# Gated convolution and memory attention trunk with normed residual output

A Trainium2 kernel in raw Bass, and a series of changes to it. Each change is traced through the code, then its result is given.

The kernel runs 80 pairs of input projections in four macros of 20, then 16 output pairs of two 128-token tiles each. A pair is formed from seven block products on the tensor queue, with every operand split into a high and a low part, accumulated in `bank_a`, `bank_x` and `bank_b`; output pairs add the attention products M0 and M1. The scalar queue empties banks into `s1`, `p5` and `u2` and takes roots and exponentials, while the vector queue builds weights, adds, gates, and in `finish` scales each tile by `yrs` and `post_gain` and adds its `x_res` row. The sync queue loads operands, and the pool queue keeps intermediates in DRAM and loads `post_gain` and the residual rows. Semaphores such as `unit_done`, `c11_done`, `yrs_done` and `y_final` order the queues.

## The inputs

The reference program's inputs, by name, type and shape:

~~~text
x: float32 [1, 4096, 1024]
mem: float32 [1, 256, 1024]
pre_norm: float32 [1, 1024]
post_norm: float32 [1, 1024]
mem_norm: float32 [1, 1024]
w_mem_kv: float32 [1, 1024, 1024]
w_out: float32 [1, 1536, 1024]
w_in_a: float32 [1, 1024, 5120]
conv_a: float32 [1, 3, 1024]
w_in_b: float32 [0, 1024, 3584]
sinks_b: float32 [0, 16]
w_in_c: float32 [0, 1024, 5120]
relbias_c: float32 [0, 16, 257]
w_in_d: float32 [0, 1024, 5248]
mu_d: float32 [0, 3200]
w0_d: float32 [0, 1024]
w2_d: float32 [0, 64, 1024]
a0_d: float32 [0, 1024]
a2_d: float32 [0, 64, 1024]
kk_d: float32 [0, 1024]
ka_d: float32 [0, 1024]
rk_d: float32 [0, 1024]
lnw_d: float32 [0, 1024]
lnb_d: float32 [0, 1024]
~~~

## The kernel

This version passes the check below. Parts that the changes do not touch are left out, as marked.

~~~python
from contextlib import ExitStack
import concourse.bass as bass
from concourse import mybir
P = 128
D = 1024
SEQ = 4096
T = 512
NT = SEQ // T
SUB = T // P
KT = D // P
HK = KT // 2
CONV = 3
HALO = CONV - 1
MH = 4
HD = 128
NM = 256
MT = NM // P
BR = D + MH * HD
BT = BR // P
HALF = 512
EPS = 1e-6
SCALE = HD ** -0.5
MACROS = NT // 2
PAIRS = 20
PRODUCTS = 7
ALL_PAIRS = MACROS * PAIRS
UNITS0 = PAIRS * PRODUCTS
KINDS = ["m", "m"] + ["c", "u", "b", "g"] * 4 + ["q", "q"]
FIRST_C, FIRST_Q = 2, 18
LAST_ROWS = list(range(18, PAIRS)) + list(range(18))
R1, R5, R6, R3, R7, R2, R4, M0, M1 = range(PRODUCTS + 2)
SLOTS = 4
CHUNKS = 6
UNIT = 2 * HALF
X_AFTER = {2: 0, 3: 2, 4: 1, 5: 3}
OUT = MACROS
OUT_PAIRS = NT * SUB // 2
LAST_PAIR = ALL_PAIRS + OUT_PAIRS - 1
OUT_ORDER = [R1, R5, R6, R3, R7, R2, R4, M0, M1]
OUT_STEPS = [(ALL_PAIRS + j, r) for j in range(OUT_PAIRS) for r in OUT_ORDER]
OUT_X_AT = {122: 0, 123: 1, 124: 3, 125: 2}
OUT_RAW_AT = 127
KV_BLOCKS = 2 * MH
KV_AT = [17 + 2 * b for b in range(KV_BLOCKS)]
HEADS = NT * MH
SCORE_AT = [33 + 80 * n // (HEADS - 1) for n in range(HEADS)]
TURN_AT = [s + 3 for s in SCORE_AT]
WEIGH_AT = [s + 4 for s in SCORE_AT]
UNIT_OF = {}
KV_UNIT = {}
for _p in range(ALL_PAIRS):
    for _r in range(PRODUCTS):
        UNIT_OF[_p, _r] = len(UNIT_OF) + len(KV_UNIT)
        _s = (_p - (MACROS - 1) * PAIRS) * PRODUCTS + _r
        if _s in KV_AT:
            for _h in range(2):
                KV_UNIT[KV_AT.index(_s), _h] = len(UNIT_OF) + len(KV_UNIT)
FIRST_OUT = len(UNIT_OF) + len(KV_UNIT)
for _p, _r in OUT_STEPS:
    UNIT_OF[_p, _r] = len(UNIT_OF) + len(KV_UNIT)
ALL_UNITS = len(UNIT_OF) + len(KV_UNIT)
BUILT = {u: n for n, u in enumerate(sorted([u for (p, r), u in UNIT_OF.items() if p < PAIRS or p >= ALL_PAIRS]
                                           + list(KV_UNIT.values())))}
LOADS = {}
# ... lines 65 to 68 left out
PLACE, TIMES, WAS = {}, {}, {}
for _p in list(range(PAIRS)) + list(range(ALL_PAIRS, ALL_PAIRS + OUT_PAIRS)):
    for _x in (X11, X21, X22, X12) if _p < PAIRS else (X11, X21, X22, X12, G0, G1):
        if _p < PAIRS:
# ... lines 73 to 81 left out
def row_of(p):
    return p % PAIRS if p < (MACROS - 1) * PAIRS else LAST_ROWS[p % PAIRS]
def kind_of(p):
    return KINDS[row_of(p)] if p < ALL_PAIRS else "y"
def count(kinds, p):
    return sum(kind_of(n) in kinds for n in range(p))
def built_pair(p):
    return p if p < PAIRS else PAIRS + p - ALL_PAIRS
def trunk(nc, x, x_t, mem, in_gains, post_g, conv, w_in, w_kv, w_conv, w_mem, out):
    f32 = mybir.dt.float32
    f32r = mybir.dt.float32r
    ALU = mybir.AluOpType
    ACT = mybir.ActivationFunctionType
    AX = mybir.AxisListType
    with ExitStack() as ctx:
        base = -(-nc.sbuf_base // 64) * 64
        KB = 1024
        def at(name, offset, shape, dt=f32):
            return nc.alloc_sbuf_tensor_at(name, [P] + list(shape), dt, offset=base + offset)
        def sem(name):
            return ctx.enter_context(nc.semaphore(name))
# ... lines 103 to 106 left out
        X_AT = 140 * KB
        x_in = at("x_in", X_AT, [2, KT, T])
        Z_AT = 172 * KB
        zb = at("zb", Z_AT, [4, HALO + T])
        M_AT = Z_AT + 4 * (HALO + T) * 4
        mix = at("mix", M_AT, [4, T])
        U_AT = M_AT + 8 * KB
# ... lines 114 to 117 left out
        Q_AT = U_AT + 8 * KB
# ... lines 119 to 121 left out
        S_AT = Q_AT + 6 * KB
        st_w = at("st_w", S_AT, [2, HALF])
        C_AT = S_AT + 4 * KB
# ... lines 125 to 160 left out
        XP = len(x_res)
        post_gain = at("post_gain", Q_AT + 2 * KB, [D])
        psum = ctx.enter_context(nc.psum_tensor("banks", [P, 8, HALF], f32))
# ... lines 164 to 175 left out
        w_split = nc.dram_tensor("w_split", [UNITS0, P, UNIT], f32, kind="Internal").ap()
        mem_kept = nc.dram_tensor("mem_kept", [NT * SUB, P, MH, P], f32, kind="Internal").ap()
        q_kept = nc.dram_tensor("q_kept", [MACROS, MH, 2, P, T], f32, kind="Internal").ap()
        m_kept = nc.dram_tensor("m_kept", [MACROS, MH, 2, P, T], f32, kind="Internal").ap()
        g_kept = nc.dram_tensor("g_kept", [NT * SUB, 2, P, HK, P], f32, kind="Internal").ap()
# ... lines 181 to 257 left out
        Y11, Y12 = x_in[:, 0, 0:HK, :], x_in[:, 1, 0:HK, :]
        Y21, Y22 = x_in[:, 0, HK:, :], x_in[:, 1, HK:, :]
        Y_OF = [Y11, Y12, Y12, Y22, Y11, Y21, Y21]
        WM_HI = [x_r[:, 0, 0:HK, :], x_r[:, 1, 0:HK, :]]
        WM_LO = [x_r[:, 0, HK:, :], x_r[:, 1, HK:, :]]
        def flat(ap):
            return ap.rearrange("p a b -> p (a b)")
        def sums_of(tile):
            return st if tile == 1 else acc
        def raw(p, x):
            return raws[:, PLACE[p, x], :]
        def raw_landed(eng, p, x):
            eng.wait_ge(raw_dma[PLACE[p, x]], 16 * TIMES[p, x])
        def raw_used(eng, p, x):
            if x in (X11, X21):
                eng.wait_ge(w_sum, sums_before(p, R7))
            else:
                eng.wait_ge(w_lo, BUILT[UNIT_OF[p, {X12: R2, X22: R4, G0: M0, G1: M1}[x]]] + 1)
        def done_with(p, r):
            if kind_of(p) != "y":
                return UNIT_OF[p, r]
            return UNIT_OF[p, {R3: M0, R7: R7, R2: M0, R4: M1}[r]]
        def mix_free(eng, p):
            if p == ALL_PAIRS:
                eng.wait_ge(g_kept_dma, 32 * 4 * MACROS)
            else:
                eng.wait_ge(y_final, 2 * (p - ALL_PAIRS))
        def unit_source(p, r):
            if r in (R1, R2, R4, M0, M1):
                return raw(p, {R1: X11, R2: X12, R4: X22, M0: G0, M1: G1}[r])
            return st_w[:, 0, :] if r in (R5, R3) else st_w[:, 1, :]
        TEMP = {R3: u2, R7: p5, R2: s1}
        OF = {R3: 1, R7: 3, R2: 0, R4: 2}
        ORDER = {R3: 1, R7: 2, R2: 3, R4: 4}
        def temp_free(eng, p, r):
            kind = kind_of(p)
            if kind in "qcy":
                eng.wait_ge({R3: c12_done, R7: c22_done, R2: c11_done}[r], p + 1)
            elif kind == "m":
                eng.wait_ge(silu_done, 4 * count("mg", p) + ORDER[r])
            else:
                eng.wait_ge({"u": z_done, "b": b_used, "g": gated}[kind], 4 * conv_group(p) + ORDER[r])
        def sums_before(p, r):
            return 4 * built_pair(p) + min(r, 4)
        def conv_group(p):
            return (p // PAIRS) * 4 + (row_of(p) - FIRST_C) // 4
        def added_before(tile):
            return (tile - 2) * (KT - 1)
        def zb_free(eng, p):
            m = p // PAIRS
            if kind_of(p) == "q":
                if row_of(p) > FIRST_Q:
                    eng.wait_ge(q_kept_dma, 16 * (2 * m + 1))
                elif m < MACROS - 1:
                    eng.wait_ge(tap0_done, 4 * 4 * (m + 1))
                    eng.wait_ge(halo_out, 2 * 4 * (m + 1))
                else:
                    eng.wait_ge(q_kept_dma, 16 * 2 * m)
            elif row_of(p) > FIRST_C:
                eng.wait_ge(tap0_done, 4 * conv_group(p))
                eng.wait_ge(halo_out, 2 * conv_group(p))
            elif m:
                eng.wait_ge(q_kept_dma, 16 * count("q", p))
        def normed_for(m, block):
            return 2 * KT * m + (("11", "12", "22", "21") if m == 0 else ("11", "21", "12", "22")).index(block) * HK + HK
        def prefetch_steps(m):
            return (45, 55, 58), (66, 76, 79)
        @block.sync
        def _(sp):
            def load_raw(p, x):
# ... lines 328 to 331 left out
                else:
                    sub = 2 * (p - ALL_PAIRS) + (x in (X21, X22, G1))
                    if x in (G0, G1):
                        for h in range(2):
                            sp.wait_ge(mem_kept_dma[h], 16 * MH // 2 * (sub // SUB + 1))
                        src = flat(mem_kept[sub])
                    else:
                        sp.wait_ge(g_kept_dma, 32 * 4 * (sub // (2 * SUB) + 1))
                        src = flat(g_kept[sub, 1 * (x in (X22, X12))])
                sp.dma_start(raw(p, x), src).then_inc(raw_dma[PLACE[p, x]], 16)
            def load_x(n, m):
                tile, half = n % 2, n // 2
                src = x_t[2 * m + tile] if m < MACROS else w_conv[tile]
                sp.dma_start(x_in[:, tile, half * HK:(half + 1) * HK, :],
                             src[:, half * HK:(half + 1) * HK, :]).then_inc(x_dma[n], 16)
            def load_unit(u, kept):
                slot = u % SLOTS
                sp.wait_ge(unit_done, u - SLOTS + 1)
                sp.dma_start(flat(slots[:, slot, :, :].bitcast(f32)), w_split[kept]).then_inc(slot_dma[slot], 16)
# ... lines 351 to 374 left out
            def load_kv(b):
                if b >= 2:
                    sp.wait_ge(w_lo, UNITS0 + 2 * (b - 1))
                sp.dma_start(flat(raw_kv[b % 2]), w_kv[b]).then_inc(kv_dma[b % 2], 16)
            def load_q(n):
                t, h = divmod(n, MH)
                if n >= 2:
                    sp.wait_ge(q_lo_done, n - 1)
                sp.wait_ge(q_kept_dma, 16 * 2 * (t // 2 + 1))
                sp.dma_start(q_raw[n % 2], q_kept[t // 2, h, t % 2]).then_inc(q_dma[n % 2], 16)
            def load_m(n):
                t, h = divmod(n, MH)
                if n >= 2:
                    sp.wait_ge(mem_gated, n - 1)
                else:
                    sp.wait_ge(w_lo, UNITS0 + 2 * KV_BLOCKS)
                sp.wait_ge(m_kept_dma, 16 * 2 * (t // 2 + 1))
                sp.dma_start(m_raw[n % 2], m_kept[t // 2, h, t % 2]).then_inc(m_dma[n % 2], 16)
# ... lines 393 to 437 left out
        def _(pool):
# ... lines 439 to 447 left out
            def kept_as(kept, m, f):
                return kept[m, 2 * f:2 * f + 2].rearrange("f t p n -> p (f t) n")
            def keep(p):
                m, i, kind = p // PAIRS, row_of(p), kind_of(p)
                if kind == "q":
                    pool.wait_ge(c12_done, p + 1)
                    pool.wait_ge(c22_done, p + 1)
                    pool.wait_ge(c11_done, p + 1)
                    pool.wait_ge(copied, count("qcy", p) + 1)
                    pool.dma_start(kept_as(q_kept, m, i - FIRST_Q), zb[:, :, HALO:]).then_inc(q_kept_dma, 16)
# ... lines 458 to 466 left out
            def keep_gated(n):
                t, h = divmod(n, MH)
                pool.wait_ge(mem_gated, n + 1)
                pool.dma_start(mem_kept[t * SUB:(t + 1) * SUB, :, h, :].rearrange("s p n -> p s n"),
                               gated_mem[:, n % 2, :].rearrange("p (s n) -> p s n", n=P)).then_inc(mem_kept_dma[n % 2], 16)
# ... lines 472 to 481 left out
            def load_residual(n):
                if n >= XP:
                    pool.wait_ge(out_dma[n % XP], 16 * (n // XP))
                pool.dma_start(x_res[n % XP], x[n * P:(n + 1) * P, :]).then_inc(x_res_dma[n % XP], 16)
            for h in range(2):
                pool.wait_ge(mem_kept_dma[h], 16 * HEADS // 2)
            pool.dma_start(post_gain[:], post_g).then_inc(post_dma, 16)
            pool.wait_ge(w_mem_lo, 1)
            load_residual(0)
# ... lines 491 to 496 left out
            for n in range(XP):
                pool.wait_ge(out_dma[n], 16 * len(range(n, NT * SUB, XP)))
        @block.scalar
        def _(act):
            def first_squares(tile, k):
                act.wait_ge(x_dma[tile + 2 * (k // HK)], 16)
                nc.scalar.activation(first_sq[:, tile, k:k + 2, :], x_in[:, tile, k:k + 2, :],
                                     ACT.Square).then_inc(first_sq_done, 1)
# ... lines 505 to 514 left out
            def root(tile, n=T):
                act.wait_ge(sums_done, tile + 1)
                sums = first_sums[tile] if tile < 2 else token_sums[:, 0:n]
                nc.scalar.activation(sums_of(tile)[:, 0:n], sums, ACT.Sqrt, scale=1.0 / D,
                                     bias=eps[:]).then_inc(sd_done, 1)
            def build_hi(u, src):
                slot = u % SLOTS
                if u >= SLOTS:
                    act.wait_ge(unit_done, u - SLOTS + 1)
                    if u < UNITS0:
                        act.wait_ge(slot_kept[slot], 16 * (u // SLOTS))
                nc.scalar.activation(slots[:, slot, 0, :], src, ACT.Copy).then_inc(w_hi, 1)
            def unit_hi(p, r):
                if r in (R1, R2, R4, M0, M1):
                    raw_landed(act, p, {R1: X11, R2: X12, R4: X22, M0: G0, M1: G1}[r])
                else:
                    act.wait_ge(w_sum, sums_before(p, r))
                build_hi(UNIT_OF[p, r], unit_source(p, r))
            def ahead(m, step):
                n = step + SLOTS
                if m == 0 and n < UNITS0:
                    unit_hi(n // PRODUCTS, n % PRODUCTS)
                elif m == MACROS - 1 and n >= UNITS0:
                    unit_hi(*OUT_STEPS[n - UNITS0])
                elif m == OUT and n < len(OUT_STEPS):
                    unit_hi(*OUT_STEPS[n])
            def kv_hi(b, half):
                act.wait_ge(kv_dma[b % 2], 16 * (b // 2 + 1))
                build_hi(KV_UNIT[b, half], raw_kv[b % 2][:, half, :])
            def operand_hi(m, r):
                if m:
                    act.wait_ge(unit_done, UNIT_OF[m * PAIRS - 1, r] + 1)
                if m == OUT and r in (R1, R3, R2):
                    act.wait_ge(x_dma[{R1: 0, R3: 3, R2: 2}[r]], 16 * (OUT + 1))
                elif r == R1:
                    act.wait_ge(normed, normed_for(m, "11"))
# ... lines 551 to 563 left out
            def evacuate(p, r):
                m, kind, a = p // PAIRS, kind_of(p), bank_a[p % 2]
                if r in (R1, R5, R6):
                    act.wait_ge(unit_done, UNIT_OF[p, r] + 1)
                if r == R4:
                    act.wait_ge(unit_done, done_with(p, R4) + 1)
# ... lines 570 to 573 left out
                elif r == R5:
                    if p:
                        temp_free(act, p - 1, R7)
                    nc.scalar.activation(p5[:], bank_x, ACT.Copy).then_inc(p5_done, 1)
                elif r == R6:
                    if p:
# ... lines 580 to 587 left out
                if kind in "mg" and r in (R3, R7, R2, R4):
# ... lines 589 to 598 left out
                    else:
                        act.wait_ge({R3: c12_done, R7: c22_done, R2: c11_done}[r], p + 1)
                        src = TEMP[r][:]
                        dst = src if kind == "g" else mix[:, OF[r], :]
# ... lines 603 to 616 left out
            def query(n):
                act.wait_ge(q_dma[n % 2], 16 * (n // 2 + 1))
                if n:
                    act.wait_ge(scores_done, n)
                nc.scalar.activation(q_hi[:], q_raw[n % 2], ACT.Copy).then_inc(q_hi_done, 1)
            def soften(n):
                act.wait_ge(nmax_done, n + 1)
                if n >= 2:
                    act.wait_ge(turned_done, n - 1)
                for s in range(SUB):
                    nc.scalar.activation(probs[:, n % 2, s, :], scores[:, s, :], ACT.Exp, scale=SCALE, bias=nmax[:, s:s + 1],
                                         accum_out=rsum[:, s:s + 1]).then_inc(exp_done, 1)
            def turned(n):
                act.wait_ge(turned_done, n + 1)
                if n:
                    act.wait_ge(pv_done, n)
                nc.scalar.activation(flat(pt_hi[:]), flat(probs_t), ACT.Copy).then_inc(pt_hi_done, 1)
# ... lines 634 to 644 left out
            def memory(p, r, step):
                if 6 <= step < 6 + KT // 2:
                    for k in (2 * (step - 6), 2 * (step - 6) + 1):
                        act.wait_ge(mem_dma, 16)
                        if k == 0:
                            act.wait_ge(normed, NT * KT)
                            nc.scalar.activation(acc[:, 0:NM], mem_in[:, k, :], ACT.Square).then_inc(sq_done, 1)
                        else:
                            if k > 2 or added_before(NT):
                                act.wait_ge(acc_done, added_before(NT) + max(k - 2, 0))
                            nc.scalar.activation(sqt[:, k % 2, 0:NM], mem_in[:, k, :], ACT.Square).then_inc(sq_done, 1)
                if step == 12:
                    root(NT, NM)
                if step == 15:
                    act.wait_ge(normed, NT * KT + KT)
                    nc.scalar.activation(mem_hi[:], mem_in[:], ACT.Copy).then_inc(mem_hi_done, 1)
                if step + 1 in KV_AT:
# ... lines 662 to 706 left out
            def norm_root(n):
# ... lines 708 to 710 left out
                if n % 2 == 0:
                    act.wait_ge(c12_done, p + 1)
                    act.wait_ge(c11_done, p + 1)
                else:
                    act.wait_ge(copied, count("qcy", p) + 1)
                    act.wait_ge(c22_full, p - ALL_PAIRS + 1)
                if n >= 2:
                    act.wait_ge(ysd_done, n - 1)
# ... lines 719 to 725 left out
            for n, (p, r) in enumerate(OUT_STEPS):
# ... lines 727 to 737 left out
                if n == 2:
                    act.wait_ge(w_mem_dma[0], 16)
                    act.wait_ge(hop_lo_done, OUT * PRODUCTS + R7 + 1)
                    nc.scalar.activation(WM_HI[0], w_raw[:], ACT.Copy).then_inc(w_mem_hi, 1)
                if n == 3:
# ... lines 743 to 747 left out
        def _(dve):
            def add_square(tile, k, n=T):
                dve.wait_ge(sq_done, (tile - 2) * KT + k + 1)
                if k > 1:
                    dve.wait_ge(acc_done, added_before(tile) + k - 1)
                dst = sums_of(tile)[:, 0:n]
                nc.vector.tensor_tensor(dst, sqt[:, k % 2, 0:n], dst, ALU.add).then_inc(acc_done, 1)
            def inverse(tile, n=T):
                dve.wait_ge(sd_done, tile + 1)
                dst = sums_of(tile)[:, 0:n]
                nc.vector.reciprocal(dst, dst).then_inc(rs_done, 1)
            def norm(tile, k):
                dve.wait_ge(rs_done, tile + 1)
                row = x_in[:, tile % 2, k, :]
                nc.vector.scalar_tensor_tensor(out=row, in0=row, scalar=gains[:, 0, k:k + 1], in1=sums_of(tile)[:],
                                               op0=ALU.mult, op1=ALU.mult).then_inc(normed, 1)
            def token_sum(m, n):
# ... lines 765 to 771 left out
                elif n == 1:
                    if m < OUT:
                        dve.wait_ge(normed, normed_for(m, "22"))
                    else:
                        dve.wait_ge(x_dma[3], 16 * (OUT + 1))
                    dve.wait_ge(hop_lo_done, m * PRODUCTS + R5 + 1)
                    dst, a, b = Y12, Y22, Y12
                elif n == 2:
# ... lines 780 to 785 left out
            def operand_lo(m, r):
                dve.wait_ge(hop_hi_done, m * PRODUCTS + r + 1)
                nc.vector.tensor_tensor(hop_lo[:, r, :, :], Y_OF[r], hop_hi[:, r, :, :].bitcast(f32),
                                        ALU.subtract).then_inc(hop_lo_done, 1)
            def weight_sum(p, r):
                if r == R5:
                    raw_landed(dve, p, X21)
                    raw_landed(dve, p, X22)
                    if p:
                        dve.wait_ge(w_lo, BUILT[UNIT_OF[PAIRS - 1 if p == ALL_PAIRS else p - 1, R3]] + 1)
                    args = st_w[:, 0, :], raw(p, X21), raw(p, X22), ALU.add
                elif r == R6:
                    raw_landed(dve, p, X11)
                    dve.wait_ge(w_sum, sums_before(p, R5))
                    args = st_w[:, 1, :], st_w[:, 0, :], raw(p, X11), ALU.subtract
                elif r == R3:
                    raw_landed(dve, p, X12)
                    dve.wait_ge(w_lo, BUILT[UNIT_OF[p, R5]] + 1)
                    dve.wait_ge(w_sum, sums_before(p, R6))
                    args = st_w[:, 0, :], raw(p, X12), st_w[:, 1, :], ALU.subtract
                else:
                    dve.wait_ge(w_lo, BUILT[UNIT_OF[p, R6]] + 1)
                    args = st_w[:, 1, :], raw(p, X11), raw(p, X21), ALU.subtract
                nc.vector.tensor_tensor(*args).then_inc(w_sum, 1)
            def split_lo(u, src):
                dve.wait_ge(w_hi, BUILT[u] + 1)
                slot = u % SLOTS
                nc.vector.tensor_tensor(slots[:, slot, 1, :], src, slots[:, slot, 0, :].bitcast(f32),
                                        ALU.subtract).then_inc(w_lo, 1)
            def build(p, r):
                if r + 1 in (R5, R6, R3, R7):
                    weight_sum(p, r + 1)
                split_lo(UNIT_OF[p, r], unit_source(p, r))
            def ahead(m, step):
                n = step + SLOTS
                if m == 0 and n < UNITS0:
                    build(n // PRODUCTS, n % PRODUCTS)
                elif m == MACROS - 1 and n >= UNITS0:
                    build(*OUT_STEPS[n - UNITS0])
                elif m == OUT and n < len(OUT_STEPS):
                    build(*OUT_STEPS[n])
            def kv_lo(b, half):
                split_lo(KV_UNIT[b, half], raw_kv[b % 2][:, half, :])
# ... lines 829 to 834 left out
                    cols = slice((b - MH) * HD, (b - MH + 1) * HD)
                    nc.vector.tensor_tensor(v_lo[:, :, cols], v_turned.rearrange("p (a d) -> p a d", a=MT),
                                            v_hi[:, :, cols].bitcast(f32), ALU.subtract).then_inc(kv_lo_done, 1)
            def add(p, r):
                kind = kind_of(p)
                dve.wait_ge(unit_done, done_with(p, r) + 1)
                if r == R3:
                    dve.wait_ge(u2_done, p + 1)
                    src, done = bank_x, c12_done
                elif r == R7:
                    dve.wait_ge(p5_done, p + 1)
                    src, done = bank_a[p % 2], c22_done
                else:
                    dve.wait_ge(s1_done, p + 1)
                    src, done = bank_b, c11_done
                dst = TEMP[r][:]
                if kind in "qc":
                    if r == R3:
                        zb_free(dve, p)
                    dst = zb[:, OF[r], HALO:]
                if kind == "y":
                    if r in (R3, R7):
                        mix_free(dve, p)
                    dst = mix[:, OF[r], :]
                nc.vector.tensor_tensor(dst, src, TEMP[r][:], ALU.add).then_inc(done, 1)
            def use(p, r):
                kind, n, group = kind_of(p), OF[r], conv_group(p)
                if r != R4:
                    src = TEMP[r][:]
                elif kind == "g":
                    src = st[:]
                else:
                    dve.wait_ge(unit_done, UNIT_OF[p, R4] + 1)
                    src = bank_a[p % 2]
                if kind == "g":
                    dve.wait_ge(silu_done, 4 * count("mg", p) + ORDER[r])
                    dve.wait_ge(b_used, 4 * group + ORDER[r])
                elif r != R4:
                    dve.wait_ge({R3: c12_done, R7: c22_done, R2: c11_done}[r], p + 1)
                if kind == "u":
                    dst, done = zb[:, n, HALO:], z_done
                    if r == R4:
                        dve.wait_ge(copied, count("qcy", p))
                else:
                    dst, done = mix[:, n, :], (b_used if kind == "b" else gated)
                    if kind == "b":
                        dve.wait_ge(tap0_done, 4 * group + n + 1)
                nc.vector.tensor_tensor(dst, src, dst, ALU.mult).then_inc(done, 1)
# ... lines 883 to 913 left out
            def query(n):
                dve.wait_ge(q_hi_done, n + 1)
                nc.vector.tensor_tensor(q_lo[:], q_raw[n % 2], q_hi[:].bitcast(f32), ALU.subtract).then_inc(q_lo_done, 1)
            def row_maxima(n):
                dve.wait_ge(scores_done, n + 1)
                if n:
                    dve.wait_ge(exp_done, n * SUB)
                nc.vector.tensor_reduce(rmax[:], scores, AX.X, ALU.max).then_inc(rmax_done, 1)
                dve.wait_ge(rmax_done, n + 1)
                nc.vector.tensor_scalar(nmax[:], rmax[:], -SCALE, None, ALU.mult).then_inc(nmax_done, 1)
            def soften(n):
                dve.wait_ge(exp_done, (n + 1) * SUB)
                nc.vector.reciprocal(rinv[:], rsum[:]).then_inc(rinv_done, 1)
                dve.wait_ge(rinv_done, n + 1)
                for s in range(SUB):
                    row = probs[:, n % 2, s, :]
                    nc.vector.tensor_scalar(row, row, rinv[:, s:s + 1], None, ALU.mult).then_inc(probs_done, 1)
            def turned(n):
                dve.wait_ge(pt_hi_done, n + 1)
                nc.vector.tensor_tensor(flat(pt_lo[:]), flat(probs_t), flat(pt_hi[:]).bitcast(f32),
                                        ALU.subtract).then_inc(pt_lo_done, 1)
            def gate(n):
                dve.wait_ge(pv_done, n + 1)
                dve.wait_ge(m_dma[n % 2], 16 * (n // 2 + 1))
                if n >= 2:
                    dve.wait_ge(mem_kept_dma[n % 2], 16 * (n // 2))
                nc.vector.tensor_tensor(gated_mem[:, n % 2, :], mem_o, m_raw[n % 2], ALU.mult).then_inc(mem_gated, 1)
# ... lines 941 to 956 left out
            def memory(p, r, step):
                if 7 <= step < 7 + KT // 2:
                    for k in (2 * (step - 7), 2 * (step - 7) + 1):
                        if k == 0:
                            continue
                        dve.wait_ge(sq_done, (NT - 2) * KT + k + 1)
                        if k > 1:
                            dve.wait_ge(acc_done, added_before(NT) + k - 1)
                        nc.vector.tensor_tensor(acc[:, 0:NM], sqt[:, k % 2, 0:NM], acc[:, 0:NM],
                                                ALU.add).then_inc(acc_done, 1)
                if step == 12:
                    inverse(NT, NM)
                if 13 <= step < 15:
                    dve.wait_ge(rs_done, NT + 1)
                    for k in range(HK * (step - 13), HK * (step - 13) + HK):
                        row = mem_in[:, k, :]
# ... lines 973 to 1010 left out
            for p in range(ALL_PAIRS):
                m, i = divmod(p, PAIRS)
                kind = kind_of(p)
                for r in range(PRODUCTS):
                    step = i * PRODUCTS + r
                    if m + 1 == MACROS:
# ... lines 1017 to 1020 left out
                        attention(step)
                    if r in (R3, R7, R2):
                        add(p, r)
                    if r == R1 and p and kind_of(p - 1) == "g":
                        use(p - 1, R4)
                    if kind in "ub":
                        if r in (R3, R7, R2, R4):
                            use(p, r)
                    if kind == "g" and r in (R7, R2, R4):
                        use(p, {R7: R3, R2: R7, R4: R2}[r])
                    if kind == "u" and r == R4:
                        convolve(p, 0)
                    if kind == "b" and r in (R1, R5, R6):
                        convolve(p, r - R1 + 1)
                    if m == 0 and step in (R5, R3, R2):
                        operand_lo(0, {R5: R7, R3: R2, R2: R4}[r])
                    if m == 0 and step == R6:
                        for k in range(HK, KT):
                            norm(0, k)
                    if m == 0 and step == R7:
                        token_sum(0, 3)
                    ahead(m, step)
                    if i == PAIRS - 1:
                        if r in (R5, R6, R7, R2, R4):
                            operand_lo(m + 1, {R5: R1, R6: R5, R7: R6, R2: R3, R4: R7}[r])
                        if r in (R6, R3):
                            token_sum(m + 1, {R6: 1, R3: 2}[r])
                    if m and step == R1:
                        operand_lo(m, R2)
                        token_sum(m, 3)
                    if m and step == R5:
                        operand_lo(m, R4)
                    if m + 1 < MACROS:
                        for half, (squares, sums, norms) in enumerate(prefetch_steps(m)):
                            tile = 2 * (m + 1) + half
                            if 0 < step - 1 - squares < KT:
                                add_square(tile, step - 1 - squares)
                            if step == sums + 2:
                                inverse(tile)
                            if 0 <= step - norms < KT:
                                norm(tile, step - norms)
                        if step == 92:
                            token_sum(m + 1, 0)
                    elif step == 130:
                        token_sum(OUT, 0)
                    if m + 1 == MACROS:
                        memory(p, r, step)
            def finish(n):
                one = slice(n % 2, n % 2 + 1)
                y, row = flat(mix[:, n % 2 * 2:n % 2 * 2 + 2, :]), x_res[n % XP]
                dve.wait_ge(ysd_done, n + 1)
                nc.vector.reciprocal(yrs[:, one], ysd[:, one]).then_inc(yrs_done, 1)
                dve.wait_ge(yrs_done, n + 1)
                if n == 0:
                    dve.wait_ge(post_dma, 16)
                nc.vector.scalar_tensor_tensor(out=y, in0=y, scalar=yrs[:, one], in1=post_gain[:],
                                               op0=ALU.mult, op1=ALU.mult).then_inc(y_scaled, 1)
                dve.wait_ge(x_res_dma[n % XP], 16 * (n // XP + 1))
                dve.wait_ge(y_scaled, n + 1)
                nc.vector.tensor_tensor(row, y, row, ALU.add).then_inc(y_final, 1)
            for n, (p, r) in enumerate(OUT_STEPS):
                j = p - ALL_PAIRS
                if n == 0:
                    use(ALL_PAIRS - 1, R4)
                if n and OUT_STEPS[n - 1][1] == M1:
                    finish(2 * (OUT_STEPS[n - 1][0] - ALL_PAIRS))
                if r == R5 and j:
                    finish(2 * j - 1)
                for output in (R3, R7, R2):
                    if UNIT_OF[p, r] == done_with(p, output):
                        add(p, output)
                if r == M1:
                    dve.wait_ge(unit_done, UNIT_OF[p, M1] + 1)
                    dve.wait_ge(c22_done, p + 1)
                    nc.vector.tensor_tensor(mix[:, 3, :], bank_m[p % 2], mix[:, 3, :], ALU.add).then_inc(c22_full, 1)
                if n == 0:
                    operand_lo(OUT, R2)
                    token_sum(OUT, 3)
                if n == 1:
                    operand_lo(OUT, R4)
                ahead(OUT, n)
                if n in (3, 4):
                    half = n - 3
                    dve.wait_ge(w_mem_hi, half + 1)
                    dve.wait_ge(hop_lo_done, (OUT + 1) * PRODUCTS)
                    nc.vector.tensor_tensor(WM_LO[half], (w_raw[:], Y22)[half], WM_HI[half].bitcast(f32),
                                            ALU.subtract).then_inc(w_mem_lo, 1)
            finish(NT * SUB - 2)
            finish(NT * SUB - 1)
        @block.tensor
        def _(pe):
            def product(dst, left, right, first, last):
                (a, b), (c, d) = left, right
                nc.tensor.matmul(dst, a, c, start=first, stop=False, skip_group_check=True)
                nc.tensor.matmul(dst, a, d, start=False, stop=False, skip_group_check=True)
                return nc.tensor.matmul(dst, b, c, start=False, stop=last, skip_group_check=True)
            def sum_first(tile):
                pe.wait_ge(first_added, (tile + 1) * HK)
                nc.tensor.matmul(first_sums[tile], ones[:], first_sq[:, tile, 0, :], start=True,
                                 stop=True).then_inc(sums_done, 1)
            def sum_tokens(tile, n=T):
                pe.wait_ge(acc_done, added_before(tile + 1))
                pe.wait_ge(sd_done, tile)
                nc.tensor.matmul(token_sums[:, 0:n], ones[:], sums_of(tile)[:, 0:n], start=True,
                                 stop=True).then_inc(sums_done, 1)
            def unit(u):
                return slots[:, u % SLOTS, 0, :], slots[:, u % SLOTS, 1, :]
            def unit_ready(u):
                if u in BUILT:
                    pe.wait_ge(w_lo, BUILT[u] + 1)
                else:
                    pe.wait_ge(slot_dma[u % SLOTS], 16 * LOADS[u])
# ... lines 1133 to 1140 left out
            def multiply(p, r):
                m, i = divmod(p, PAIRS)
                if p > ALL_PAIRS:
                    i = p
                dst = {R5: bank_x, R3: bank_x, R2: bank_b}.get(r, bank_a[p % 2])
                u = UNIT_OF[p, r]
                unit_ready(u)
                if i == 0:
                    pe.wait_ge(hop_lo_done, m * PRODUCTS + r + 1)
                if r == R1 and p >= 2:
                    bank_read(p - 2)
                elif r == R5 and p:
                    pe.wait_ge(c12_done, p)
                elif r == R6:
                    pe.wait_ge(s1_done, p + 1)
                elif r == R3:
                    pe.wait_ge(p5_done, p + 1)
                elif r == R7:
                    pe.wait_ge(u2_done, p + 1)
                elif r == R2 and p:
                    pe.wait_ge(c11_done, p)
                elif r == R4:
                    pe.wait_ge(c22_done, p + 1)
                starts = (R1, R5, R2)
                for k in range(HK):
                    w = [a[:, k * P:(k + 1) * P] for a in unit(u)]
                    op = product(dst, w, [a[:, r, k, :] for a in (hop_hi, hop_lo)], k == 0 and r in starts, k == HK - 1)
                op.then_inc(unit_done, 1)
            def keys_values(b):
                if b == 0:
                    pe.wait_ge(mem_lo_done, 1)
                elif b <= MH:
                    pe.wait_ge(kv_lo_done, b)
                else:
                    pe.wait_ge(v_copied, b - MH)
                for half in range(2):
                    u = KV_UNIT[b, half]
                    unit_ready(u)
                    for k in range(HK):
                        w = [a[:, k * P:(k + 1) * P] for a in unit(u)]
                        kk = half * HK + k
                        op = product(kv_out, w, [a[:, kk, :] for a in (mem_hi, mem_lo)], kk == 0, kk == KT - 1)
                    op.then_inc(unit_done, 1)
            def turn_values(b):
                pe.wait_ge(v_copied, b - MH + 1)
                if b > MH:
                    pe.wait_ge(kv_lo_done, b)
                for a in range(MT):
                    op = nc.tensor.transpose(v_turned[:, a * HD:(a + 1) * HD], v_t[:, a * P:(a + 1) * P], ident[:])
                op.then_inc(v_turned_done, 1)
            def score(n):
                h = n % MH
                pe.wait_ge(q_lo_done, n + 1)
                if n:
                    pe.wait_ge(exp_done, n * SUB)
                else:
                    pe.wait_ge(kv_lo_done, KV_BLOCKS)
                keys = [a[:, h, :] for a in (k_hi, k_lo)]
                for s in range(SUB):
                    op = product(scores[:, s, :], [a[:, s * P:(s + 1) * P] for a in (q_hi, q_lo)], keys, True, True)
                op.then_inc(scores_done, 1)
            def turn(n):
                pe.wait_ge(probs_done, (n + 1) * SUB)
                if n:
                    pe.wait_ge(mem_gated, n)
                for s in range(SUB):
                    for a in range(MT):
                        op = nc.tensor.transpose(probs_t[:, a, s * P:(s + 1) * P], probs[:, n % 2, s, a * P:(a + 1) * P], ident[:])
                op.then_inc(turned_done, 1)
            def weigh(n):
                h = n % MH
                pe.wait_ge(pt_lo_done, n + 1)
                for a in range(MT):
                    values = [u[:, a, h * HD:(h + 1) * HD] for u in (v_hi, v_lo)]
                    op = product(mem_o, values, [u[:, a, :] for u in (pt_hi, pt_lo)], a == 0, a == MT - 1)
                op.then_inc(pv_done, 1)
            def add_memory(p, r):
                unit_ready(UNIT_OF[p, r])
                first = p == ALL_PAIRS
                if r == M0:
                    outputs = [(1, bank_x, False), (0, bank_b, False)]
                else:
                    outputs = [(1, bank_m[p % 2], True), (0, bank_a[p % 2], False)]
                    if first:
                        pe.wait_ge(exp_done, HEADS * SUB)
                    if p - ALL_PAIRS >= 2:
                        pe.wait_ge(c22_full, p - ALL_PAIRS - 1)
                for half, dst, start in outputs:
                    if r == M1 and half == 0:
                        pe.wait_ge(c22_done, p + 1)
                    if first and r == M0:
                        pe.wait_ge(w_mem_lo, half + 1)
                    for k in range(MH):
                        g = [a[:, k * P:(k + 1) * P] for a in unit(UNIT_OF[p, r])]
                        w = [a[:, k, :] for a in (WM_HI[half], WM_LO[half])]
                        op = product(dst, g, w, start and k == 0, k == MH - 1)
                op.then_inc(unit_done, 1)
            pe.wait_ge(consts_set, 5)
            sum_first(0)
            sum_first(1)
            for p in range(ALL_PAIRS):
                m, i = divmod(p, PAIRS)
                for r in range(PRODUCTS):
# ... lines 1244 to 1249 left out
                    else:
                        if step == 11:
                            sum_tokens(NT, NM)
                        if step - 1 in KV_AT and KV_AT.index(step - 1) >= MH:
                            turn_values(KV_AT.index(step - 1))
# ... lines 1255 to 1261 left out
                        for n in range(HEADS):
                            if step == WEIGH_AT[n]:
                                weigh(n)
            for n, (p, r) in enumerate(OUT_STEPS):
                if r in (M0, M1):
                    add_memory(p, r)
                else:
                    multiply(p, r)
def kernel(**inputs):
# ... lines 1271 to 1277 left out
    def columns(w, col):
        return w[:, col:col + P].reshape(2, HK, P, P).transpose(2, 0, 1, 3).reshape(P, 2, HALF)
    def pair(col):
        first, second = columns(w_in, col), columns(w_in, col + P)
        return np.stack([first[:, 0], second[:, 0], second[:, 1], first[:, 1]])
    cols = [gate_col + D, gate_col + D + 2 * P]
# ... lines 1284 to 1300 left out
    for name, a in ins.items():
        arrays[f"in_{name}"] = np.ascontiguousarray(a)
        args.append(nc.dram_tensor(f"in_{name}", list(a.shape), mybir.dt.from_np(a.dtype), kind="ExternalInput").ap())
    out = nc.dram_tensor("out_x", [SEQ, D], mybir.dt.float32, kind="ExternalOutput").ap()
# ... lines 1305 to 1308 left out
~~~

## The check

Each version is built for the chip and then run in the instruction-level simulator with its race detector on. The run must end, and the outputs must be finite and agree with the reference within bounds. A version can fail by a data race (a PSUM bank conflict among them), a semaphore race, a deadlock, NaN or inf, wrong values, a read of memory that it has not written, or a refusal by the build. The simulator fills memory that was never written with NaN and refuses most reads of bytes that still belong to an earlier tile.

## Change 1, to the kernel above

~~~diff
--- before.py
+++ after.py
@@ -853,7 +853,7 @@
                         zb_free(dve, p)
                     dst = zb[:, OF[r], HALO:]
                 if kind == "y":
-                    if r in (R3, R7):
+                    if r == R3:
                         mix_free(dve, p)
                     dst = mix[:, OF[r], :]
                 nc.vector.tensor_tensor(dst, src, TEMP[r][:], ALU.add).then_inc(done, 1)
@@ -1071,8 +1071,6 @@
                 dve.wait_ge(ysd_done, n + 1)
                 nc.vector.reciprocal(yrs[:, one], ysd[:, one]).then_inc(yrs_done, 1)
                 dve.wait_ge(yrs_done, n + 1)
-                if n == 0:
-                    dve.wait_ge(post_dma, 16)
                 nc.vector.scalar_tensor_tensor(out=y, in0=y, scalar=yrs[:, one], in1=post_gain[:],
                                                op0=ALU.mult, op1=ALU.mult).then_inc(y_scaled, 1)
                 dve.wait_ge(x_res_dma[n % XP], 16 * (n // XP + 1))
@@ -1218,7 +1216,8 @@
                 unit_ready(UNIT_OF[p, r])
                 first = p == ALL_PAIRS
                 if r == M0:
-                    outputs = [(1, bank_x, False), (0, bank_b, False)]
+                    outputs = [(1, bank_x, False), (0, bank_b, not first)]
+                    pe.wait_ge(c11_done, p)
                 else:
                     outputs = [(1, bank_m[p % 2], True), (0, bank_a[p % 2], False)]
                     if first:
~~~

In `add`, the wait of `mix_free` stays only for R3, the `post_dma` wait leaves `finish`, and M0 starts `bank_b` after the first output pair, behind a `c11_done` wait. Two things are to be checked: whether R2's products are still in `bank_b` when `add` reads it, and whether `post_gain` and `mix[:, 3, :]` are ordered against their DMAs without the removed waits.

`OUT_ORDER` runs R2 before M0, and both write `bank_b`. From pair 81 on, `not first` makes M0's first matmul there a starting one, so R2's products are overwritten before `add(p, R2)`, which waits for M0, reads the bank. `c11_done >= p` orders only the previous pair's read. This fault surfaces only when outputs are compared.

Pair 79 is the sixteenth "g" pair, and `mix_free` for `ALL_PAIRS` waits for `g_kept_dma` at 32 * 4 * 4 = 512. `done_with` gives M0 for R3 but R7 for R7, so in pair 80 `add(p, R7)` stands ahead of `add(p, R3)` in the vector queue. It now waits only on `unit_done` and `p5_done`. `p5` is refilled behind `gated`, which counts multiplications, and the raw weights of pair 80's R products load behind `g_kept_dma` at 128. Neither covers 512, so `mix[:, 3, :]` is written while the last `g_kept` DMA may still read it.

`finish(0)` also reads `post_gain` without a `post_dma` wait, but it comes later, after M1.

Verdict: it fails with a data race.

Result: the version failed with a data race.

~~~text
RaceCondition: Single-core race (core 0)
WRITE(mix_55) without proper synchronization with prior op READ(mix_55) that updates g_kept_dma to 512, but this WRITE only waited on g_kept_dma >= 480. The prior op is SDMA packets on SWDGE queue 0 (qPoolDynamic) engines 0,1,2,3,4,5,6,7,8,9,10,11,12,13,14,15 (#81 on engine 0).
Prior Instruction I-2125 :  PL DMACopy out=[dt.float32@g_kept_set+3211648:[[512, 128], [131072, 8], [1, 128]]] in=[dt.float32@mix_55_set+1024:[[2048, 128], [128, 8], [1, 128]]] queue=qPoolDynamic mode=Copy oob_is_err=True cce_op=AluOpType.bypass single_packet=False ant_dge_precooked=False  update:S[g_kept_dma]+=16
[cut]
~~~

## Change 2, to the kernel above

~~~diff
--- before.py
+++ after.py
@@ -36,8 +36,9 @@
 OUT = MACROS
 OUT_PAIRS = NT * SUB // 2
 LAST_PAIR = ALL_PAIRS + OUT_PAIRS - 1
-OUT_ORDER = [R1, R5, R6, R3, R7, R2, R4, M0, M1]
-OUT_STEPS = [(ALL_PAIRS + j, r) for j in range(OUT_PAIRS) for r in OUT_ORDER]
+FIRST_ORDER = [R1, R5, R6, R3, R7, R2, R4, M0, M1]
+OUT_ORDER = [R1, R5, R6, R3, M0, R7, R2, M1, R4]
+OUT_STEPS = [(ALL_PAIRS + j, r) for j in range(OUT_PAIRS) for r in (OUT_ORDER if j else FIRST_ORDER)]
 OUT_X_AT = {122: 0, 123: 1, 124: 3, 125: 2}
 OUT_RAW_AT = 127
 KV_BLOCKS = 2 * MH
@@ -1105,7 +1106,6 @@
                     dve.wait_ge(hop_lo_done, (OUT + 1) * PRODUCTS)
                     nc.vector.tensor_tensor(WM_LO[half], (w_raw[:], Y22)[half], WM_HI[half].bitcast(f32),
                                             ALU.subtract).then_inc(w_mem_lo, 1)
-            finish(NT * SUB - 2)
             finish(NT * SUB - 1)
         @block.tensor
         def _(pe):
@@ -1161,7 +1161,7 @@
                     pe.wait_ge(c11_done, p)
                 elif r == R4:
                     pe.wait_ge(c22_done, p + 1)
-                starts = (R1, R5, R2)
+                starts = (R1, R5) if p > ALL_PAIRS else (R1, R5, R2)
                 for k in range(HK):
                     w = [a[:, k * P:(k + 1) * P] for a in unit(u)]
                     op = product(dst, w, [a[:, r, k, :] for a in (hop_hi, hop_lo)], k == 0 and r in starts, k == HK - 1)
~~~

Output pairs after the first run M0 before R7 and M1 before R4, R2 no longer starts `bank_b` there, and the closing `finish(NT * SUB - 2)` goes. Two things are to be checked: whether the unit that `done_with` names for R2 and R4 is the last to write its bank, and whether some product starts `bank_b` afresh in each later pair.

`done_with` still names M0 for R2 and M1 for R4. In pair 81 the order is R1, R5, R6, R3, M0, R7, R2, M1, R4, so M0's unit lies two before R2's. The vector loop therefore calls `add(81, R2)` at M0's step, behind `unit_done` for M0 and `s1_done >= 82`; R6's product already waited for that `s1_done` count.

On the tensor queue `multiply(81, R2)` waits for its unit, which `ahead` built four steps earlier, and for `c11_done >= 81`, which `add(80, R2)` supplied. Nothing holds it until the vector read of pair 81 ends. Its matmuls write `bank_b` while `add` reads it, and the Trainium skill's PSUM page calls two engines in one bank and quadrant at once a collision error. R4 has the same fault later in the pair: its evacuation awaits M1's unit, not R4's own.

For the second place, R2 is absent from `starts` after pair 80 and M0 carries `False`, so no product starts `bank_b` afresh. That corrupts values only.

Verdict: it fails with a data race.

Result: the version failed with a data race.

~~~text
PsumBankConflict: PSUM bank conflict (core 0): DVE READ(banks) and the earlier PE WRITE(banks) both use PSUM bank 3, partitions 0-31, and nothing orders them: the earlier instruction is PE instruction #7985 and engine DVE is only synchronized with PE instructions through #7965. Two engines may not access one 2048-byte PSUM bank within the same 32-partition quadrant at the same time, reads included and whether or not their bytes overlap (here partitions 0-127 on PE and 0-127 on DVE): the bank is one single-ported RAM per partition and the hardware does not arbitrate. On trn2 the NEFF runs to completion and NRT reports TRAINIUM_NC_ERROR_TYPE_PSUM_COLLISION (NRT_EXEC_COMPLETED_WITH_ERR, code 1004), a colliding read can return corrupted data and a colliding Activation or DVE write is mostly dropped; measured for every pairing of a PE write, an Activation read or write and a DVE read or write in one block, clean across quadrants and across banks. Order the two with a semaphore wait, or put them on different banks. (neuron-cc's scheduler fences such pairs, in a pass concourse does not run; Tile serializes the accesses to each PSUM bank.)
[cut]
~~~

## Change 3, to the kernel above

This one passes the check and is taken as given; some later changes start from it.

~~~diff
--- before.py
+++ after.py
@@ -36,8 +36,9 @@
 OUT = MACROS
 OUT_PAIRS = NT * SUB // 2
 LAST_PAIR = ALL_PAIRS + OUT_PAIRS - 1
-OUT_ORDER = [R1, R5, R6, R3, R7, R2, R4, M0, M1]
-OUT_STEPS = [(ALL_PAIRS + j, r) for j in range(OUT_PAIRS) for r in OUT_ORDER]
+FIRST_ORDER = [R1, R5, R6, R3, R7, R2, R4, M0, M1]
+OUT_ORDER = [R1, R5, R6, R3, M0, R7, R2, M1, R4]
+OUT_STEPS = [(ALL_PAIRS + j, r) for j in range(OUT_PAIRS) for r in (OUT_ORDER if j else FIRST_ORDER)]
 OUT_X_AT = {122: 0, 123: 1, 124: 3, 125: 2}
 OUT_RAW_AT = 127
 KV_BLOCKS = 2 * MH
@@ -276,7 +277,9 @@
         def done_with(p, r):
             if kind_of(p) != "y":
                 return UNIT_OF[p, r]
-            return UNIT_OF[p, {R3: M0, R7: R7, R2: M0, R4: M1}[r]]
+            if p == ALL_PAIRS:
+                return UNIT_OF[p, {R3: M0, R7: R7, R2: M0, R4: M1}[r]]
+            return UNIT_OF[p, {R3: M0, R7: R7, R2: R2, R4: R4}[r]]
         def mix_free(eng, p):
             if p == ALL_PAIRS:
                 eng.wait_ge(g_kept_dma, 32 * 4 * MACROS)
@@ -853,7 +856,7 @@
                         zb_free(dve, p)
                     dst = zb[:, OF[r], HALO:]
                 if kind == "y":
-                    if r in (R3, R7):
+                    if r == R3:
                         mix_free(dve, p)
                     dst = mix[:, OF[r], :]
                 nc.vector.tensor_tensor(dst, src, TEMP[r][:], ALU.add).then_inc(done, 1)
@@ -1071,8 +1074,6 @@
                 dve.wait_ge(ysd_done, n + 1)
                 nc.vector.reciprocal(yrs[:, one], ysd[:, one]).then_inc(yrs_done, 1)
                 dve.wait_ge(yrs_done, n + 1)
-                if n == 0:
-                    dve.wait_ge(post_dma, 16)
                 nc.vector.scalar_tensor_tensor(out=y, in0=y, scalar=yrs[:, one], in1=post_gain[:],
                                                op0=ALU.mult, op1=ALU.mult).then_inc(y_scaled, 1)
                 dve.wait_ge(x_res_dma[n % XP], 16 * (n // XP + 1))
@@ -1082,6 +1083,7 @@
                 j = p - ALL_PAIRS
                 if n == 0:
                     use(ALL_PAIRS - 1, R4)
+                    dve.wait_ge(post_dma, 16)
                 if n and OUT_STEPS[n - 1][1] == M1:
                     finish(2 * (OUT_STEPS[n - 1][0] - ALL_PAIRS))
                 if r == R5 and j:
@@ -1105,7 +1107,6 @@
                     dve.wait_ge(hop_lo_done, (OUT + 1) * PRODUCTS)
                     nc.vector.tensor_tensor(WM_LO[half], (w_raw[:], Y22)[half], WM_HI[half].bitcast(f32),
                                             ALU.subtract).then_inc(w_mem_lo, 1)
-            finish(NT * SUB - 2)
             finish(NT * SUB - 1)
         @block.tensor
         def _(pe):
@@ -1161,7 +1162,7 @@
                     pe.wait_ge(c11_done, p)
                 elif r == R4:
                     pe.wait_ge(c22_done, p + 1)
-                starts = (R1, R5, R2)
+                starts = (R1, R5) if p > ALL_PAIRS else (R1, R5, R2)
                 for k in range(HK):
                     w = [a[:, k * P:(k + 1) * P] for a in unit(u)]
                     op = product(dst, w, [a[:, r, k, :] for a in (hop_hi, hop_lo)], k == 0 and r in starts, k == HK - 1)
@@ -1218,7 +1219,8 @@
                 unit_ready(UNIT_OF[p, r])
                 first = p == ALL_PAIRS
                 if r == M0:
-                    outputs = [(1, bank_x, False), (0, bank_b, False)]
+                    outputs = [(1, bank_x, False), (0, bank_b, not first)]
+                    pe.wait_ge(c11_done, p)
                 else:
                     outputs = [(1, bank_m[p % 2], True), (0, bank_a[p % 2], False)]
                     if first:
~~~

## Change 4, on top of change 3

~~~diff
--- before.py
+++ after.py
@@ -856,7 +856,7 @@
                         zb_free(dve, p)
                     dst = zb[:, OF[r], HALO:]
                 if kind == "y":
-                    if r == R3:
+                    if r in (R3, R7):
                         mix_free(dve, p)
                     dst = mix[:, OF[r], :]
                 nc.vector.tensor_tensor(dst, src, TEMP[r][:], ALU.add).then_inc(done, 1)
@@ -1074,6 +1074,8 @@
                 dve.wait_ge(ysd_done, n + 1)
                 nc.vector.reciprocal(yrs[:, one], ysd[:, one]).then_inc(yrs_done, 1)
                 dve.wait_ge(yrs_done, n + 1)
+                if n == 0:
+                    dve.wait_ge(post_dma, 16)
                 nc.vector.scalar_tensor_tensor(out=y, in0=y, scalar=yrs[:, one], in1=post_gain[:],
                                                op0=ALU.mult, op1=ALU.mult).then_inc(y_scaled, 1)
                 dve.wait_ge(x_res_dma[n % XP], 16 * (n // XP + 1))
@@ -1083,7 +1085,6 @@
                 j = p - ALL_PAIRS
                 if n == 0:
                     use(ALL_PAIRS - 1, R4)
-                    dve.wait_ge(post_dma, 16)
                 if n and OUT_STEPS[n - 1][1] == M1:
                     finish(2 * (OUT_STEPS[n - 1][0] - ALL_PAIRS))
                 if r == R5 and j:
~~~

R7's `add` calls `mix_free` again, and the `post_dma` wait moves from the first output step back into `finish(0)`. Two things are to be checked: whether the `y_final` count that R7's `add` awaits is reached by `finish` calls earlier in the vector queue, and whether `post_gain` has landed before its first read in `finish`.

For pair 80 + j with j at least 1, `mix_free` waits for `y_final` at 2j. The vector loop calls `finish(0)` at step 9, each later `finish(2j)` at the R4 step directly behind M1, and `finish(2j - 1)` at pair j's R5. R5 is the second step of a later pair and R7 the sixth, so `finish(0)` to `finish(2j - 1)`, exactly 2j increments, stand ahead of R7's `add`. Those calls need roots of tiles whose `c12_done`, `c11_done`, `copied` and `c22_full` counts belong to earlier pairs, so none waits on this `add`.

In pair 80 the same call waits for `g_kept_dma` at 512. The last "g" pair is 79, and its last multiplication, `use(ALL_PAIRS - 1, R4)`, is queued at step 0, ahead of R7.

`finish(0)` is the first `finish` in the queue, and `dve.wait_ge(post_dma, 16)` stands there before the `scalar_tensor_tensor` that reads `post_gain`. The load's full increment of 16 means that its data has landed, and every later `finish` follows that wait on one in-order queue.

Verdict: it passes the check.

Result: the version passed the check.

## Change 5, on top of change 3

~~~diff
--- before.py
+++ after.py
@@ -1162,7 +1162,7 @@
                     pe.wait_ge(c11_done, p)
                 elif r == R4:
                     pe.wait_ge(c22_done, p + 1)
-                starts = (R1, R5) if p > ALL_PAIRS else (R1, R5, R2)
+                starts = (R1, R5, R2)
                 for k in range(HK):
                     w = [a[:, k * P:(k + 1) * P] for a in unit(u)]
                     op = product(dst, w, [a[:, r, k, :] for a in (hop_hi, hop_lo)], k == 0 and r in starts, k == HK - 1)
~~~

R2 becomes a starting product in every pair, where before it started `bank_b` only up to the first output pair. Two things are to be checked: whether `bank_b` still holds M0's products after R2's first matmul in the later output pairs, and whether the value read by `add(p, R2)` is the sum of both products.

In output pairs after the first, M0 runs before R7 and R2. `add_memory` gives `bank_b` the flag `not first`, so M0's first matmul into it starts the bank and the other eleven accumulate there. Then `multiply(p, R2)` reaches `product` with `k == 0 and r in starts` true. By the Trainium skill's PSUM page a starting matmul clears the written bits of the whole bank in the quadrants it writes and overwrites its outputs. R2 covers all 128 partitions and 512 columns of `bank_b`, so nothing of M0's part survives its first matmul.

`add(p, R2)` waits for R2's unit through `done_with`, so it is ordered and reads a finished bank. What it reads is R2's sum alone, without the attention products of `G0`. It is added to `s1` and written to `mix[:, 0, :]`.

Pair 80 is untouched, since R2 starts there and M0 adds afterwards. For pairs 81 to 95, the even tiles 2 to 30 lose M0's share of columns 0 to 511, and the wrong row is also what the post norm measures. The output disagrees with the reference.

Verdict: it gives wrong values.

Result: the version gave wrong values.

~~~text
output 0 (1, 4096, 1024): relative error 3.559e-01 (under 2e-2 is asked for); farthest at (0, 2570, 108): 1.294571876525879 for -3.5779080390930176
~~~

## Change 6, to the kernel above

~~~diff
--- before.py
+++ after.py
@@ -1082,6 +1082,7 @@
                 j = p - ALL_PAIRS
                 if n == 0:
                     use(ALL_PAIRS - 1, R4)
+                    dve.wait_ge(post_dma, 16)
                 if n and OUT_STEPS[n - 1][1] == M1:
                     finish(2 * (OUT_STEPS[n - 1][0] - ALL_PAIRS))
                 if r == R5 and j:
@@ -1105,7 +1106,6 @@
                     dve.wait_ge(hop_lo_done, (OUT + 1) * PRODUCTS)
                     nc.vector.tensor_tensor(WM_LO[half], (w_raw[:], Y22)[half], WM_HI[half].bitcast(f32),
                                             ALU.subtract).then_inc(w_mem_lo, 1)
-            finish(NT * SUB - 2)
             finish(NT * SUB - 1)
         @block.tensor
         def _(pe):
~~~

The vector queue waits for `post_dma` at the first output step as well as in `finish(0)`, and the closing `finish(NT * SUB - 2)` is removed. Two things are to be checked: whether the loop over `OUT_STEPS` finishes the last pair's even tile, and whether `post_dma` can reach 16 without work that the vector queue issues after the new wait.

`OUT_ORDER` ends in M1 for all 16 output pairs, and the loop calls an even `finish` only at the step after an M1. Pair 95's M1 is the last step, number 143, so `finish(30)` has no step to be called from. Inside the loop run the even calls 0 to 28 and the odd calls 1 to 29, which are 15 and 15. `yrs_done` and `y_final` stand at 30 when it ends.

Only `finish(31)` follows. Its own reciprocal brings `yrs_done` to 31, and `dve.wait_ge(yrs_done, n + 1)` asks for 32. No later reciprocal is queued, so the vector queue stops here. The add that would raise `y_final` lies behind the wait, and the pool queue's closing `out_dma` waits, sized for 32 tiles, cannot be met.

The new `post_dma` wait is not the cause. The load stands behind `mem_kept_dma` at 256 per half, fed by `gate`, and the printed output loop issues no `gate`; all 32 precede step 0. The queue passes that wait and deadlocks at the end.

Verdict: it deadlocks.

Result: the version deadlocked.

~~~text
DeadlockException: Deadlock detected!
simulate(): machine quiescent with 6 timeline(s) still parked — deadlock:
  Core 0: DVE is stuck at I-9980 (TensorScalarPtr, kernel.py:1076): yrs_done (Sem190) is 31 and must be >= 32. Everything found on this core that adds to it has run; DVE I-9978 (Reciprocal, kernel.py:1072) is the last in program order.
  Core 0: SP is stuck at I-21518 (EventSemaphore, just after kernel.py:341): barrier_Pool_Activation_PE_DVE_SP_release (Sem97) is 0 and must be >= 1. PL I-21521 (EventSemaphore) would add 4, but comes 6 instructions after I-2252, where PL is stuck.
  Core 0: PL is stuck at I-2252 (DMACopy, kernel.py:496): y_final (Sem192) is 30 and must be >= 31. DVE I-9983 (TensorTensor, kernel.py:1080) would add 1, but comes 2 instructions after I-9980, where DVE is stuck.
[cut]
~~~

## Change 7, to the kernel above

~~~diff
--- before.py
+++ after.py
@@ -1161,7 +1161,7 @@
                     pe.wait_ge(c11_done, p)
                 elif r == R4:
                     pe.wait_ge(c22_done, p + 1)
-                starts = (R1, R5, R2)
+                starts = (R1, R5) if p > ALL_PAIRS else (R1, R5, R2)
                 for k in range(HK):
                     w = [a[:, k * P:(k + 1) * P] for a in unit(u)]
                     op = product(dst, w, [a[:, r, k, :] for a in (hop_hi, hop_lo)], k == 0 and r in starts, k == HK - 1)
~~~

R2 stops being a starting product in output pairs after the first, while the step order and `add_memory` stay as they are. Two things are to be checked: whether some product of each later pair starts `bank_b` before others accumulate there, and whether `add(p, R2)` reads a sum free of the previous pair's products.

In pair 80 `starts` still holds R2, so its first matmul starts `bank_b` and M0 adds to it. For pairs 81 to 95 `starts` is `(R1, R5)`. R1 goes to `bank_a` and R5 to `bank_x`, while R2 reaches `bank_b` with `start=False`. M0's entry is `(0, bank_b, False)`, and M1 starts only `bank_m`. So no product of a later pair starts `bank_b`. The written bits set in pair 80 stay set, since a vector read does not clear them, and every later matmul adds to what is there.

`multiply` makes R2 wait for `c11_done >= p`, so the previous pair's read is over before new products arrive, and `add(p, R2)` waits for M0's unit. The order is complete, and no race arises.

The value is wrong all the same. After pair 80 + j the bank holds the products of j + 1 pairs, up to sixteen in pair 95. `add` puts that sum plus `s1` into `mix[:, 0, :]`, so columns 0 to 511 of the even tiles 2 to 30 carry other tiles' products, and the output is far from the reference.

Verdict: it gives wrong values.

Result: the version gave wrong values.

~~~text
output 0 (1, 4096, 1024): relative error 4.881e-01 (under 2e-2 is asked for); farthest at (0, 3131, 394): 8.056468963623047 for -0.25908970832824707
~~~

## Change 8, to the kernel above

~~~diff
--- before.py
+++ after.py
@@ -1082,6 +1082,7 @@
                 j = p - ALL_PAIRS
                 if n == 0:
                     use(ALL_PAIRS - 1, R4)
+                    dve.wait_ge(post_dma, 16)
                 if n and OUT_STEPS[n - 1][1] == M1:
                     finish(2 * (OUT_STEPS[n - 1][0] - ALL_PAIRS))
                 if r == R5 and j:
~~~

A wait for `post_dma` is added to the vector queue at the first output step, and the one in `finish(0)` stays. Two things are to be checked: whether the `mem_kept_dma` counts that precede the `post_gain` load are reached by work issued before the new wait, and whether no engine that this load depends on needs the vector queue to pass it.

`keep_gated(n)` raises `mem_kept_dma[n % 2]` by 16, so 32 heads bring each half to 256, the count that the pool queue awaits before loading `post_gain`. Each call waits for `mem_gated` at n + 1, raised by `gate(n)`. `attention(step)` runs in the vector queue's loop over `ALL_PAIRS`, and the output loop contains no `gate`. The tensor queue's last `weigh` is at step `WEIGH_AT[31]` = 117 of the last macro's 140. When the vector queue reaches the new wait, `gate(31)` has been issued with its `pv_done` and `m_dma` waits met.

What remains is the pool queue. `use(ALL_PAIRS - 1, R4)` stands before the wait and brings `gated` to 4 * 16 = 64, so pair 79's products are not held back. `pool.wait_ge(w_mem_lo, 1)`, which needs output step 3, stands after the load. The load therefore needs nothing queued behind the new wait.

`post_dma` is raised once, by 16, and stays there, so the wait in `finish(0)` at step 9 is met by the same count. Every bank, row and tile keeps its order.

Verdict: it passes the check.

Result: the version passed the check.
